# A change to a kernel

A Trainium2 kernel in raw Bass. Each change is traced through the code before it is run; then its result is given, and at the end why.

## The inputs

From the reference program:

~~~python
D_MODEL = 1024
BATCH = 1
SEQ = 256
DEPTH = 1
DEC_BATCH = 8
DEC_SEQ = 8
PAST_LEN = 2048
PAGE_SIZE = 128
DN_HEADS = 8
DN_DK = 128
DN_DV = 128
DN_CONV = 4
DN_CHUNK = 64
GM_WIDTH = 1024
GM_GROUPS = 8
GM_CHUNK = 128
N_EXPERTS = 32
TOP_K = 4
D_EXPERT = 1024
SWIGLU_LIMIT = 7.0
SWIGLU_ALPHA = 1.702
MOE_BLOCK = 128
PLE_DIM = 256
EPS = 1e-6
QK_W = DN_HEADS * DN_DK
V_W = DN_HEADS * DN_DV
QKV_W = 2 * QK_W + V_W
IN_SIZES = (QKV_W, DN_HEADS, DN_HEADS, V_W, GM_WIDTH, GM_WIDTH, D_MODEL, D_MODEL)
IN_COLS = sum(IN_SIZES)
kernel_name = 'hybrid_gdn_chunkmlp_moe_step'
~~~

The reference program's inputs, by name, type and shape:

~~~text
x_prompt: float32 [1, 256, 1024]
x_sample: float32 [8, 8, 1024]
state_delta: float32 [1, 8, 8, 128, 128]
state_conv: float32 [1, 8, 3, 3072]
p_prompt: float32 [1, 1, 256, 256]
p_sample: float32 [1, 8, 8, 256]
norm1_g: float32 [1, 1024]
w_in: float32 [1, 1024, 8208]
conv_w: float32 [1, 4, 3072]
a_log: float32 [1, 8]
dt_bias: float32 [1, 8]
dn_norm_g: float32 [1, 128]
w_proj_a: float32 [1, 1024, 1024]
gm_ln_g: float32 [1, 1024]
gm_ln_b: float32 [1, 1024]
gm_ws: float32 [1, 8, 128, 128]
gm_bs: float32 [1, 8, 128]
w_proj_b: float32 [1, 1024, 1024]
w_out: float32 [1, 1024, 1024]
norm2_g: float32 [1, 1024]
router_w: float32 [1, 1024, 32]
router_b: float32 [1, 32]
moe_w1: float32 [1, 32, 1024, 2048]
moe_b1: float32 [1, 32, 2048]
moe_w2: float32 [1, 32, 1024, 1024]
moe_b2: float32 [1, 32, 1024]
norm3_g: float32 [1, 1024]
ple_w: float32 [1, 256, 1024]
ple_gate_w: float32 [1, 1024, 1024]
final_norm_g: float32 [1024]
~~~

## The kernel

This version passes the check below. Parts that the changes do not touch are left out, as marked.

~~~python
from contextlib import ExitStack
import numpy as np
import concourse.bass as bass
from concourse import mybir
F32 = mybir.dt.float32
BF16 = mybir.dt.bfloat16
I32 = mybir.dt.int32
U32 = mybir.dt.uint32
ALU = mybir.AluOpType
ACT = mybir.ActivationFunctionType
AX = mybir.AxisListType
P = 128
D = 1024
KD = D // P
SEQ, DB, DS = 256, 8, 8
TOK = SEQ + DB * DS
TILES = ((0, 128), (128, 128), (256, 64))
H = 8
QKV = 3 * D
FT = QKV // P
TAPS = 4
G = 8
NE, TOPK = 32, 4
SLOTS = 64
MAXB = NE + TOK * TOPK // SLOTS
PLE = 256
EPS = 1e-6
LIMIT, ALPHA = 7.0, 1.702
COL_AB, COL_GATE, COL_U, COL_V, COL_MA, COL_MB = 3072, 3088, 4112, 5136, 6160, 7184
HB = 64
LEVELS = (7, 7, 3)
FAR = 16384.0
CONST = {}
# ... lines 34 to 58 left out
CONSTS = _constants()
NCONST = CONSTS.shape[1]
def hybrid_layer(nc, t):
    ctx = ExitStack()
    with ctx:
        sems = {}
        def sem(name):
            if name not in sems:
                sems[name] = ctx.enter_context(nc.semaphore(name))
            return sems[name]
        arena_words = 53000
        arena = ctx.enter_context(nc.sbuf_tensor("arena", [P, arena_words], F32))
        top = [0]
        def region(words):
            at = top[0]
            top[0] += words
            assert top[0] <= arena_words, top[0]
            return at
        def view(at, *dims):
            n = int(np.prod(dims))
            v = arena[:, at:at + n]
            if len(dims) == 1:
                return v
            names = "abcd"[:len(dims)]
            return v.rearrange(f"p ({' '.join(names)}) -> p {' '.join(names)}",
                               **{k: d for k, d in zip(names, dims)})
        UNIT = 4096
        slot_at = [region(UNIT) for _ in range(6)]
        FRONT_SLOTS = 2
# ... lines 88 to 96 left out
        small_at = region(1100)
        def cst(name, rows=P, cols=None):
            at, n = CONST[name]
            return arena[0:rows, cst_at + at:cst_at + at + (n if cols is None else cols)]
        ident = cst("ident")
# ... lines 102 to 112 left out
        ZW = 3 + SEQ + DB * (3 + DS)
        CW = ZW - 3
# ... lines 115 to 124 left out
        def heads(at):
            return view(at, H, P)
# ... lines 127 to 135 left out
        GR, S, S0x = [heads(big_at + i * 1024) for i in range(3)]
# ... lines 137 to 143 left out
        WT = view(scratch + 5120, G, P)
# ... lines 145 to 151 left out
        def small(*dims):
            n = int(np.prod(dims))
            v = view(sm[0], *dims) if len(dims) > 1 else arena[:, sm[0]:sm[0] + n]
            sm[0] += n
            assert sm[0] <= small_at + 1100
            return v
# ... lines 158 to 179 left out
        g1, g2, g3 = (colsT[:, 96 + 8 * i:104 + 8 * i] for i in range(3))
# ... lines 181 to 183 left out
        def moe(*dims):
            n = int(np.prod(dims))
            if mo[0] < big_at and mo[0] + n > v_at:
                mo[0] = big_at
            v = view(mo[0], *dims) if len(dims) > 1 else arena[:, mo[0]:mo[0] + n]
            mo[0] += n
            assert mo[0] <= small_at
            return v
        h2T = moe(KD, TOK)
        h2 = moe(3, D)
        rw = moe(KD, NE)
# ... lines 195 to 210 left out
        logitT = moe(TOK)
# ... lines 212 to 228 left out
        actT = moe(4, P)
        y_sb = moe(512)
        fng = view(slot_at[uslot3], D)
        ptok = view(slot_at[uslot3] + D, 3, PLE)
        pT = moe(2, TOK)
        h3T = h2T
        LAST_BANKS = (6, 0, 2)
        P_BANKS = (5, 3)
        PLE_BANKS = (4, 5, 6, 7, 2)
        ple_moved = y_sb[0:64]
        assert mo[0] <= small_at, (mo[0], small_at)
        ps = ctx.enter_context(nc.psum_tensor("ps", [P, 8, 512], F32))
        pj = [ps[:, 0, :], ps[:, 1, :]]
        def pair(b, n=P):
            return ps[:, b:b + 2, :].rearrange("p a (h c) -> p (a h) c", c=P)[:, :, 0:n]
        G01, G23, G45 = (lambda n=P: pair(2, n)), (lambda n=P: pair(4, n)), (lambda n=P: pair(6, n))
        def blocks64(bank):
            return ps[:, bank, :].rearrange("p (h c) -> p h c", c=HB)
        def fill_at_level(tt, lev):
            return 2 if (lev == 0) == (tt < 2) else 1
        def masks_before(tt):
            return sum(min(n, 6) for n in LEVELS[:tt])
        w_in = t["w_in"][0].rearrange("(k p) n -> p k n", p=P)
        chunk_src = [w_in[:, :, c * 512:(c + 1) * 512] for c in range(6)]
        for col in (COL_GATE, COL_U, COL_V, COL_MA, COL_MB):
            chunk_src += [w_in[:, :, col + c * 512:col + (c + 1) * 512] for c in range(2)]
        for name in ("w_proj_a", "w_proj_b", "w_out"):
            w = t[name][0].rearrange("(k p) n -> p k n", p=P)
            chunk_src += [w[:, :, c * 512:(c + 1) * 512] for c in range(2)]
        NCH = len(chunk_src)
        C_GATE, C_U, C_V, C_MA, C_MB, C_PA, C_PB, C_WO = 6, 8, 10, 12, 14, 16, 18, 20
        landed = [sem(f"weights_landed{s}") for s in range(6)]
        used = [sem(f"weights_used{s}") for s in range(6)]
        N_QKV, N_AB, N_GATE, N_U, N_V, N_MA, N_MB, N_YA, N_YB, N_WO, N_END = (
            0, 24, 25, 33, 41, 47, 55, 63, 71, 79, 85)
        free_at = [4 * (c + 1) for c in range(6)]
        for n0, per in ((N_GATE, 4), (N_U, 4), (N_V, 3), (N_MA, 4), (N_MB, 4), (N_YA, 4), (N_YB, 4), (N_WO, 3)):
            free_at += [n0 + per, n0 + 2 * per]
        proj_done = sem("projection_done")
        bank_free = [sem("projection_bank0_free"), sem("projection_bank1_free")]
        def bank_wait(pe, n):
            if n >= 2:
                pe.wait_ge(bank_free[n % 2], n // 2)
        def evacuated(eng, n):
            eng.wait_ge(bank_free[n % 2], n // 2 + 1)
        def chunk_wait(eng, c):
            eng.wait_ge(landed[c % FRONT_SLOTS], 16 * (c // FRONT_SLOTS + 1))
        before = [len([c for c in range(NCH) if c % FRONT_SLOTS == s]) for s in range(6)]
        uslot = [(u + 2) % 6 for u in range(6)]
        class Chain:
            def __init__(self, eng, s):
                self.eng, self.s, self.n = eng, s, 0
            def __call__(self, ins):
                self.n += 1
                ins.then_inc(self.s, 1)
            def wait(self):
                self.eng.wait_ge(self.s, self.n)
            def link(self, ins):
                self(ins)
                self.wait()
        block = ctx.enter_context(nc.Block())
        @block.sync
        def _(sp):
# ... lines 292 to 300 left out
            for c in range(FRONT_SLOTS):
                sp.dma_start(slots[c], chunk_src[c]).then_inc(landed[c], 16)
                if c == 0:
                    sp.dma_start(wab, w_in[:, :, COL_AB:COL_AB + 16]).then_inc(sem("ab_in"), 16)
                    sp.dma_start(alog, t["a_log"].broadcast_to([P, H])).then_inc(sem("ab_in"), 16)
                    sp.dma_start(dtb, t["dt_bias"].broadcast_to([P, H])).then_inc(sem("ab_in"), 16)
            def chunk(c):
                sp.wait_ge(proj_done, free_at[c - FRONT_SLOTS])
                sp.dma_start(slots[c % FRONT_SLOTS], chunk_src[c]).then_inc(landed[c % FRONT_SLOTS], 16)
# ... lines 310 to 313 left out
            for h in range(H):
# ... lines 315 to 322 left out
                for b in range(DB):
                    sp.dma_start(wnat8[DS * b:DS * b + DS, :, DS * b:DS * b + DS],
                                 t["gm_ws"][0, :, 0:DS, 0:DS].rearrange("g t s -> t g s")).then_inc(sem("mlp_in"), 16)
                sp.dma_start(lng, t["gm_ln_g"].broadcast_to([P, D])).then_inc(sem("mlp_in"), 16)
                sp.dma_start(lnb, t["gm_ln_b"].broadcast_to([P, D])).then_inc(sem("mlp_in"), 16)
                sp.dma_start(bsb.rearrange("p g t -> p (g t)"),
                             t["gm_bs"].rearrange("a g t -> a (g t)").broadcast_to([P, G * P])).then_inc(sem("mlp_in"), 16)
            sp.wait_ge(sem("S0_product"), 2 * H)
            sp.wait_ge(sem("stored"), 16)
            sp.dma_start(rw, t["router_w"][0].rearrange("(k p) e -> p k e", p=P)).then_inc(sem("router_in"), 16)
            sp.dma_start(rbias, t["router_b"].broadcast_to([P, NE])).then_inc(sem("router_in"), 16)
            sp.dma_start(b12[0:NE, 0:2 * D], t["moe_b1"][0]).then_inc(sem("router_in"), 16)
            sp.dma_start(b12[0:NE, 2 * D:3 * D], t["moe_b2"][0]).then_inc(sem("router_in"), 16)
# ... lines 336 to 341 left out
            def unit_src(e, u):
                if u < 4:
                    return t["moe_w1"][0, e, u * 256:(u + 1) * 256, :].rearrange("(k p) n -> p k n", p=P)
                return t["moe_w2"][0, e, (u - 4) * 512:(u - 3) * 512, :].rearrange("(k p) n -> p k n", p=P)
            def unit_dst(u):
                return slots[uslot[u]].rearrange("p k n -> p (k n)").rearrange("p (k n) -> p k n", k=2 if u < 4 else 4)
# ... lines 348 to 376 left out
            sp.dma_start(ptok[0:64, 2, :], t["p_sample"][0].rearrange("b s d -> (b s) d")).then_inc(sem("ple_in"), 16)
            sp.dma_start(fng, t["final_norm_g"].rearrange("(a d) -> a d", a=1).broadcast_to([P, D])).then_inc(sem("ple_in"), 16)
            for tt, (t0, tn) in enumerate(TILES):
                sp.wait_ge(sem("y_ready"), tt + 1)
# ... lines 381 to 385 left out
        def _(pool):
# ... lines 387 to 389 left out
            def fill_old(n):
                if n >= 3:
                    pool.wait_ge(sem("conv_done"), n - 2)
                    pool.wait_ge(sem("last3_done"), 2 * (n - 2))
                pool.wait_ge(sem("old_turned"), n // 4 + 1)
                zs = zpad[n % 3][:, 3 + SEQ:].rearrange("p (b j) -> p b j", b=DB)
                pool.tensor_copy(zs[:, :, 0:3], oldT[:, n, :].rearrange("p (b j) -> p b j", b=DB)).then_inc(sem("old_filled"), 1)
            def keep_last(n):
                evacuated(pool, n)
                zs = zpad[n % 3][:, 3 + SEQ:].rearrange("p (b j) -> p b j", b=DB)
                pool.tensor_copy(last3[:, n, 0:3], zpad[n % 3][:, SEQ:SEQ + 3]).then_inc(sem("last3_done"), 1)
                pool.tensor_copy(last3[:, n, 3:27].rearrange("p (b j) -> p b j", b=DB), zs[:, :, DS:DS + 3]).then_inc(sem("last3_done"), 1)
            fill_old(0)
            for n in range(FT):
# ... lines 404 to 412 left out
            def load_state(i):
                pool.dma_start(S0[i % 4], t["state_delta"][0, :, i % H].rearrange("b k v -> k b v")).then_inc(sem(f"S0_in{i % 4}"), 16)
# ... lines 415 to 474 left out
        def _(pe):
            def mm(out, lhsT, rhs, first, last):
                return pe.matmul(out, lhsT, rhs, start=first, stop=last, skip_group_check=True)
            pe.wait_ge(sem("consts_in"), 16)
            pe.wait_ge(sem("rows_loaded"), 16 * 6)
            pe.transpose(pj[1][:, 0:121], rows_in[0:121, :], ident[0:121, 0:121]).then_inc(sem("rows_turned"), 1)
            for g in range(6):
                for i in range(4):
                    f = 4 * g + i
                    m = pe.transpose(ps[:, 2 + g, 24 * i:24 * i + 24], sc_rows[0:24, f * P:(f + 1) * P], ident[0:24, 0:24])
                m.then_inc(sem("old_done"), 1)
            pe.wait_ge(sem("xn_ready"), 3)
            for k in range(KD):
                if k == 1:
                    pe.wait_ge(sem("cols_ready"), 1)
                elif k >= 2:
                    pe.wait_ge(sem(("hT_ready", "hT_odd_ready")[k % 2]), k // 2)
                for tt, (t0, tn) in enumerate(TILES):
                    m = pe.transpose(pj[k % 2][:, t0:t0 + tn], x[0:tn, tt, k * P:(k + 1) * P], ident[0:tn, 0:tn])
                m.then_inc(sem("hT_done"), 1)
            def features(n, c, m, rhs, ks=range(KD)):
                chunk_wait(pe, c)
                bank_wait(pe, n)
                for k in ks:
                    last = mm(pj[n % 2][:, 0:TOK], slots[c % FRONT_SLOTS][:, k, m * P:(m + 1) * P], rhs[:, k, :], k == 0, k == KD - 1)
                if k == KD - 1:
                    last.then_inc(proj_done, 1)
            def rows(n, c, tt, lhs, ks=range(KD)):
                t0, tn = TILES[tt]
                chunk_wait(pe, c)
                bank_wait(pe, n)
                if tt == 2:
                    for k in ks:
# ... lines 508 to 513 left out
                if k == KD - 1:
                    last.then_inc(proj_done, 1)
            pe.wait_ge(sem("hT_ready"), KD // 2)
            pe.wait_ge(sem("hT_odd_ready"), KD // 2)
            for n in range(FT):
                features(n, n // 4, n % 4, hT)
# ... lines 520 to 527 left out
            pe.wait_ge(sem("ab_in"), 48)
            bank_wait(pe, N_AB)
            for tt, (t0, tn) in enumerate(TILES):
                for k in range(KD):
# ... lines 532 to 540 left out
            def fill(halves=2):
                for _ in range(halves):
                    n, part = divmod(filled[0], 2)
                    filled[0] += 1
                    ks = range(KD // 2 * part, KD // 2 * (part + 1))
                    if n < N_V:
                        features(n, C_GATE + (n - N_GATE) // 4, (n - N_GATE) % 4, hT, ks)
                    elif n < N_MA:
                        rows(n, C_V + (n - N_V) // 3, (n - N_V) % 3, hT, ks)
                    else:
                        features(n, C_MA + (n - N_MA) // 4, (n - N_MA) % 4, hT, ks)
# ... lines 552 to 712 left out
                    m.then_inc(sem("mix_done"), 1)
            for i in range(6, 8):
                features(N_YA + i, C_PA + 1, i - 4, oT)
            pe.wait_ge(sem("us_ready"), 6)
            for i in range(8):
                features(N_YB + i, C_PB + i // 4, i % 4, uT)
            pe.wait_ge(sem("merged"), KD)
            for half in range(2):
                for tt in range(3):
                    rows(N_WO + 3 * half + tt, C_WO + half, tt, mixT)
            def select(value, tiles=(0, 1, 2)):
                pe.wait_ge(sem("psel_ready"), value)
                for tt in tiles:
                    tn = TILES[tt][1]
                    for g in range(2):
                        m = mm(ps[64 * g:64 * g + 64, 3, :], Psel[0:tn, tt, :], h2[0:tn, tt, 512 * g:512 * g + 512], tt == 0, tt == 2)
                if tt == 2:
                    m.then_inc(sem("sel_done"), 1)
            pe.wait_ge(sem("xn_ready"), 6)
            pe.wait_ge(sem("router_in"), 16 * 4)
            for k in range(KD):
                bank_wait(pe, N_END + k)
                for tt, (t0, tn) in enumerate(TILES):
                    m = pe.transpose(pj[(N_END + k) % 2][:, t0:t0 + tn], h2[0:tn, tt, k * P:(k + 1) * P], ident[0:tn, 0:tn])
                m.then_inc(sem("hT_done"), 1)
                for j in ([k - 1] if 0 < k < KD - 1 else [k - 1, k] if k else []):
                    evacuated(pe, N_END + j)
                    m = mm(ps[0:NE, 5, 0:TOK], rw[:, j, :], h2T[:, j, :], j == 0, j == KD - 1)
            m.then_inc(sem("logits_done"), 1)
            pe.wait_ge(sem("logitT_ready"), 1)
            for tt, (t0, tn) in enumerate(TILES):
                m = pe.transpose(ps[0:tn, 6, NE * tt:NE * tt + NE], logitT[0:NE, t0:t0 + tn], ident[0:NE, 0:NE])
            m.then_inc(sem("logits_done"), 1)
            pe.wait_ge(sem("mask_ready"), 1)
            for tt, (t0, tn) in enumerate(TILES):
                for s in range(tt + 1):
                    lhs = cst("before", tn, tn) if s == tt else cst("ones", P, tn)
                    m = mm(ps[0:tn, 3, NE * tt:NE * tt + NE], lhs, mask[0:TILES[s][1], s, :], s == 0, s == tt)
            for tt, (t0, tn) in enumerate(TILES):
                m = mm(ps[0:NE, 4, 0:1], mask[0:tn, tt, :], cst("ones", tn, 1), tt == 0, tt == 2)
            m.then_inc(sem("rank_done"), 1)
            pe.wait_ge(sem("blocks_ready"), 1)
            mm(ps[0:NE, 4, 8:9], cst("tri", NE, NE), cnt[0:NE, 4:5], True, True).then_inc(sem("through_done"), 1)
            pe.wait_ge(sem("rank_ready"), 3)
            for tt, (t0, tn) in enumerate(TILES):
                pe.transpose(ps[0:NE, 5, t0:t0 + tn], pos[0:tn, tt, :], ident[0:tn, 0:tn])
                m = pe.transpose(ps[0:NE, 6, t0:t0 + tn], gmat[0:tn, tt, :], ident[0:tn, 0:tn])
            m.then_inc(sem("rankT_done"), 1)
            select(1, (0, 1))
# ... lines 762 to 766 left out
            mm(ps[0:1, 4, 128:192], cst("eid", NE), Eb[0:NE, :], True, True)
            mm(ps[0:1, 4, 192:224], cnt[0:NE, 5:6], ident[0:NE, 0:NE], True, True).then_inc(sem("perblock_done"), 1)
            select(1, (2,))
            def turn_rows(value):
                pe.wait_ge(sem("xsel_ready"), value)
                for j in range(4):
                    m = pe.transpose(ps[:, 5, P * j:P * j + P], xsel[:, P * j:P * j + P], ident)
                m.then_inc(sem("xT_done"), 1)
            def combine(tt, y_value, free_value):
                t0, tn = TILES[tt]
                if tt == 0:
                    pe.wait_ge(sem("ysb_ready"), y_value)
                    pe.wait_ge(sem("pgT_ready"), y_value)
                pe.wait_ge(sem("comb_free"), free_value)
                for g in range(2):
                    m = mm(ps[:, 6 + g, :], PgT[64 * g:64 * g + 64, t0:t0 + P], y_sb[64 * g:64 * g + 64, :], True, True)
                m.then_inc(sem("comb_done"), 1)
# ... lines 784 to 857 left out
            def ple_products(n, bank, lhsT, weights, kn):
                tt = min(n // 2, 2)
                t0, tn = TILES[tt]
                for k in range(kn):
                    if tt < 2:
                        m = mm(ps[:, bank, :], lhsT[:, k, t0:t0 + tn], weights(k, n % 2), k == 0, k == kn - 1)
                    else:
                        for g in range(2):
                            m = mm(ps[64 * g:64 * g + 64, bank, :], lhsT[:, k, t0:t0 + tn], weights(k, g), k == 0, k == kn - 1)
                return m
            for n in range(5):
                if n == 2:
                    pe.wait_ge(sem("comb_free"), nb * 3 + 2)
                elif n == 4:
                    pe.wait_ge(sem("comb_free"), nb * 3 + 4)
                ple_products(n, PLE_BANKS[n], pT, lambda k, g: wp[:, k, 512 * g:512 * g + 512], 2).then_inc(sem("ple_done"), 1)
            pe.wait_ge(sem("xn_ready"), 9)
            for k in range(KD):
                if k >= 2:
                    pe.wait_ge(sem(("hT_ready", "hT_odd_ready")[k % 2]), KD // 2 + k // 2)
                for tt, (t0, tn) in enumerate(TILES):
                    m = pe.transpose(ps[:, k % 2, t0:t0 + tn], h2[0:tn, tt, k * P:(k + 1) * P], ident[0:tn, 0:tn])
                m.then_inc(sem("hT_done"), 1)
            pe.wait_ge(sem("hT_ready"), KD)
            pe.wait_ge(sem("hT_odd_ready"), KD)
            for half in range(2):
                pe.wait_ge(landed[uslot[half]], 16 * (before[uslot[half]] + NE + 1))
            for n in range(5):
                if n >= 2:
                    pe.wait_ge(sem("ple_sig_ready"), n - 1)
                ple_products(n, n % 2, h3T, lambda k, g: slots[uslot[g]][:, k, :], KD).then_inc(sem("ple_done"), 1)
        @block.scalar
        def _(act):
            ch = Chain(act, sem("act_chain"))
            ACTF = nc.scalar.activation
            def rms(tt, squares):
                tn = TILES[tt][1]
                ch.link(ACTF(squares[0:tn], x[0:tn, tt, :], ACT.Square, accum_out=ssq[0:tn, tt:tt + 1]))
                ACTF(rstd[0:tn, tt:tt + 1], ssq[0:tn, tt:tt + 1], ACT.Sqrt, bias=eps_col[0:tn], scale=1.0 / D).then_inc(sem("rms_ready"), 1)
            act.wait_ge(sem("zeroed"), 4)
            ACTF(warm, eps_col, ACT.Sqrt)
            act.wait_ge(sem("x_in"), 32)
            for tt in range(3):
                rms(tt, view(qkv_at + tt * D, D))
            act.wait_ge(sem("cols_ready"), 1)
            for k in range(0, KD, 2):
                act.wait_ge(sem("hT_done"), k + 1)
                ACTF(hT[:, k, :], pj[k % 2][:, 0:TOK], ACT.Copy, scale=g1[:, k:k + 1]).then_inc(sem("hT_ready"), 1)
            def silu_part(n):
                act.wait_ge(sem("conv_done"), n + 1)
                if n >= 2:
                    act.wait_ge(sem("silu_done"), 2 * (n - 1))
                ACTF(sg[n % 2][:, 0:CW], cv[n % 2][:, 0:CW], ACT.Sigmoid).then_inc(sem("sig_done"), 1)
            act.wait_ge(sem("pool_zeroed"), 3)
            for n in range(FT):
# ... lines 913 to 917 left out
                ACTF(zs[:, :, 3:3 + DS], pj[n % 2][:, SEQ:TOK].rearrange("p (b j) -> p b j", b=DB), ACT.Copy)
                ACTF(zpad[n % 3][:, 3:3 + SEQ], pj[n % 2][:, 0:SEQ], ACT.Copy).then_inc(bank_free[n % 2], 1)
                if n:
                    silu_part(n - 1)
                m = n - 4
                if 0 <= m < 2 * H:
                    act.wait_ge(sem("sumsq_done"), m + 1)
                    ACTF(rs[:, m, :], ps[:, 2 + m % 6, 0:TOK], ACT.Copy).then_inc(sem("ln_done"), 1)
            silu_part(FT - 1)
            act.wait_ge(sem("consts_in"), 16)
# ... lines 928 to 935 left out
            def keep(halves=2):
                for _ in range(halves):
# ... lines 938 to 942 left out
                    if N_V <= n < N_MA:
# ... lines 944 to 948 left out
                        else:
                            for g in range(2):
                                c0 = 512 * half + 256 * g
                                m = ACTF(vtok[0:64, 2, c0:c0 + 256], pj[n % 2][64 * g:64 * g + 64, 0:256], ACT.Copy)
                        m.then_inc(bank_free[n % 2], 1)
                    else:
                        dst = gateT if n < N_U else uT if n < N_V else maT if n < N_MB else mbT
                        i = (n - N_GATE) % 8 if n < N_V else (n - N_MA) % 8
                        ACTF(dst[:, i, :], pj[n % 2][:, 0:TOK], ACT.Copy).then_inc(bank_free[n % 2], 1)
            ch(ACTF(rs, rs, ACT.Ln, bias=cst("eps")))
            keep()
            ch.wait()
            ACTF(rs[:, 0:H], rs[:, 0:H], ACT.Exp, bias=cst("qscale"), scale=-0.5).then_inc(sem("rs_ready"), 1)
            keep()
            ACTF(rs[:, H:2 * H], rs[:, H:2 * H], ACT.Exp, scale=-0.5).then_inc(sem("rs_ready"), 1)
            act.wait_ge(sem("gce_ready"), 1)
            ch(ACTF(dcol, dcol, ACT.Exp))
# ... lines 966 to 969 left out
            for tt, (t0, tn) in enumerate(TILES):
# ... lines 971 to 986 left out
                for lev in range(LEVELS[tt]):
                    i = L0 + lev
                    if lev == 6:
# ... lines 990 to 992 left out
                        act.wait_ge(sem("W_done"), i + 1)
                        ACTF(Wd[64:128], blocks64(6)[64:128], ACT.Copy).then_inc(sem("W_ready"), 1)
                    elif lev:
                        act.wait_ge(sem("W_done"), i + 1)
                        ACTF(Wd[0:tn], blocks64(6)[0:tn], ACT.Copy).then_inc(sem("W_ready"), 1)
                    keep(fill_at_level(tt, lev))
                if tt == 1:
                    keep()
                keep(1)
                if tt < 2:
                    act.wait_ge(sem("r_done"), tt + 1)
                    ACTF(r[0:tn], G45()[0:tn], ACT.Copy).then_inc(sem("r_ready"), 1)
                    keep()
                else:
# ... lines 1007 to 1012 left out
                act.wait_ge(sem("u_done"), tt + 1)
                ACTF(W[0:tn], G01()[0:tn], ACT.Copy).then_inc(sem("u_ready"), 1)
                keep(4)
                act.wait_ge(sem("sumsq_done"), 2 * H + tt + 1)
                ACTF(rT[:, :, 0:tn], G01(tn), ACT.Ln, bias=cst("eps"), scale=1.0 / P).then_inc(sem("ln_done"), 1)
                act.wait_ge(sem("ln_done"), 2 * H + tt + 1)
                ACTF(rT[:, :, 0:tn], rT[:, :, 0:tn], ACT.Exp, scale=-0.5).then_inc(sem("rs_ready"), 1)
                if tt < 2:
                    keep()
            def spread_u(h):
                if h >= 3:
                    act.wait_ge(sem("S0_product"), 2 * (h - 1))
                for b in range(4):
                    m = ACTF(XT[0:64, b, :], W[0:64, h, :], ACT.Copy, scale=cst("seq4", 64)[:, b:b + 1])
                m.then_inc(sem("uexp_odd_ready"), 1)
            act.wait_ge(sem("u_ready"), 3)
            spread_u(1)
            act.wait_ge(sem("o_normed"), 3)
            ACTF(sgm, gateT, ACT.Sigmoid).then_inc(sem("branch_sig_ready"), 1)
            spread_u(3)
            keep()
            ACTF(maT, maT, ACT.Sigmoid).then_inc(sem("branch_sig_ready"), 1)
            keep(3)
            spread_u(5)
            spread_u(7)
            assert left[0] == 2 * N_YA
            for n in (N_YA - 1, N_YA - 2):
                evacuated(act, n)
            ACTF(mbT, mbT, ACT.Sigmoid).then_inc(sem("branch_sig_ready"), 1)
            for tt, (t0, tn) in enumerate(TILES):
                act.wait_ge(sem("vc_ready"), tt + 1)
                ch.link(ACTF(squares[0:tn], vtok[0:tn, tt, :], ACT.Square, accum_out=mvar[0:tn, tt:tt + 1]))
            ACTF(mrs, mvar, ACT.Sqrt, bias=cst("eps"), scale=1.0 / D).then_inc(sem("ln_std_ready"), 1)
            for tt in range(3):
                evacuated(act, N_WO + 3 + tt)
                rms(tt, h2[:, tt, :])
            for k in range(0, KD, 2):
                n = N_END + k
                act.wait_ge(sem("hT_done"), KD + k + 1)
                ACTF(h2T[:, k, :], pj[n % 2][:, 0:TOK], ACT.Copy, scale=g2[:, k:k + 1]).then_inc(bank_free[n % 2], 1)
            act.wait_ge(sem("top_ready"), 1)
            ACTF(gates[:, :, 0:TOPK], gates[:, :, 0:TOPK], ACT.Exp).then_inc(sem("gexp_ready"), 1)
            def rows_out(value):
                act.wait_ge(sem("sel_done"), value)
                ACTF(xsel, ps[:, 3, :], ACT.Copy).then_inc(sem("xsel_ready"), 1)
            rows_out(1)
            act.wait_ge(sem("tables_ready"), 1)
            nb = act.value_load(tab[0:1, 96 + NE - 1:96 + NE], min_val=1, max_val=MAXB)
            with act.Fori(0, nb) as b:
                act.wait_ge(sem("glu_gate_ready"), b + 1)
                ACTF(s_sb, g_sb, ACT.Sigmoid, scale=ALPHA).then_inc(sem("glu_sig_ready"), 1)
                rows_out(b + 2)
                act.wait_ge(sem("actT_done"), b + 1)
                ACTF(actT.rearrange("p j c -> p (j c)"), ps[:, 4, :], ACT.Copy).then_inc(sem("actT_ready"), 1)
                act.wait_ge(sem("y_done"), b + 1)
                ACTF(y_sb, ps[:, 2, :], ACT.Copy).then_inc(sem("ysb_ready"), 1)
                act.wait_ge(sem("pgT_done"), b + 2)
                ACTF(PgT[:, 0:TOK], ps[:, 4, 0:TOK], ACT.Copy).then_inc(sem("pgT_ready"), 1)
            act.wait_ge(sem("pT_done"), 1)
            for k in range(2):
                ACTF(pT[:, k, :], ps[:, P_BANKS[k], 0:TOK], ACT.Copy).then_inc(sem("pT_ready"), 1)
            for tt in range(3):
                act.wait_ge(sem("comb_free"), nb * 3 + 2 + tt)
                rms(tt, h2[:, tt, :])
            for k in range(0, KD, 2):
                act.wait_ge(sem("hT_done"), 2 * KD + k + 1)
                ACTF(h3T[:, k, :], ps[:, k % 2, 0:TOK], ACT.Copy, scale=g3[:, k:k + 1]).then_inc(sem("hT_ready"), 1)
            for n in range(5):
                act.wait_ge(sem("ple_done"), 5 + n + 1)
                if n >= 2:
                    act.wait_ge(sem("ple_added"), n - 1)
                ACTF([g_sb, u_sb][n % 2], ps[:, n % 2, :], ACT.Sigmoid).then_inc(sem("ple_sig_ready"), 1)
                if n % 2 or n == 4:
                    tt = n // 2
                    act.wait_ge(sem("ple_added"), n + 1)
                    rms(tt, h2[:, tt, :])
        @block.vector
        def _(dve):
            ch = Chain(dve, sem("dve_chain"))
            TT, TS, STT = dve.tensor_tensor, dve.tensor_scalar, dve.scalar_tensor_tensor
            def over_heads(ap, rows, n):
                return ap.rearrange("p (a c) -> p a c", a=1).broadcast_to([rows, H, n])
            dve.memset(eps_col, EPS).then_inc(sem("zeroed"), 1)
            dve.memset(mvar, 1.0).then_inc(sem("zeroed"), 1)
            dve.memset(msum, 0.0).then_inc(sem("zeroed"), 1)
            dve.memset(ab, 0.0).then_inc(sem("zeroed"), 1)
            def normalise(k, tt, dst):
                tn = TILES[tt][1]
                dve.wait_ge(sem("rms_ready"), 3 * (k - 1) + tt + 1)
                ch.link(dve.reciprocal(rstd[0:tn, tt:tt + 1], rstd[0:tn, tt:tt + 1]))
                TS(dst[0:tn, tt, :], x[0:tn, tt, :], rstd[0:tn, tt:tt + 1], None, ALU.mult).then_inc(sem("xn_ready"), 1)
            for tt in range(3):
                if tt == 2:
                    dve.wait_ge(sem("rows_turned"), 1)
                    dve.tensor_copy(colsT[:, 0:121], pj[1][:, 0:121]).then_inc(sem("cols_ready"), 1)
                normalise(1, tt, x)
            dve.wait_ge(sem("cols_ready"), 1)
            for k in range(1, KD, 2):
                dve.wait_ge(sem("hT_done"), k + 1)
                TS(hT[:, k, :], pj[k % 2][:, 0:TOK], g1[:, k:k + 1], None, ALU.mult).then_inc(sem("hT_odd_ready"), 1)
            for g in range(6):
                dve.wait_ge(sem("old_done"), g + 1)
                dve.tensor_copy(oldT[:, 4 * g:4 * g + 4, :], ps[:, 2 + g, 0:96].rearrange("p (f j) -> p f j", f=4)).then_inc(sem("old_turned"), 1)
            def samples(w):
                return w[:, 3 + SEQ:3 + SEQ + DB * (3 + DS)].rearrange("p (b j) -> p b j", b=DB)[:, :, 0:DS]
            def silu_mul(n):
                dve.wait_ge(sem("sig_done"), n + 1)
                TT(qkvT[:, n, 0:SEQ], cv[n % 2][:, 0:SEQ], sg[n % 2][:, 0:SEQ], ALU.mult).then_inc(sem("silu_done"), 1)
                TT(qkvT[:, n, SEQ:TOK].rearrange("p (b j) -> p b j", b=DB), samples(cv[n % 2]), samples(sg[n % 2]),
                   ALU.mult).then_inc(sem("silu_done"), 1)
# ... lines 1123 to 1139 left out
            ch(dve.tensor_copy(ab[0:64, 2, :], pj[0][0:64, 32:48]))
            dve.tensor_copy(ab[:, 0:2, :], pj[0][:, 0:32].rearrange("p (a c) -> p a c", a=2)).then_inc(bank_free[0], 1)
            evacuated(dve, N_AB)
            ch.wait()
            def wide8(ap):
                return ap.rearrange("p (a c) -> p a c", a=1).broadcast_to([P, 3, 8])
# ... lines 1146 to 1167 left out
            for tt, (t0, tn) in enumerate(TILES):
# ... lines 1169 to 1175 left out
                TT(X[0:tn, :, 0:tn], over_heads(tri, tn, tn),
                   gg[0:tn, tt, :].rearrange("p (a c) -> p a c", c=1).broadcast_to([tn, H, tn]), ALU.mult).then_inc(sem("RH_ready"), 1)
                dve.wait_ge(sem("GR_ready"), tt + 1)
                if tt:
# ... lines 1180 to 1200 left out
                for lev in range(LEVELS[tt]):
# ... lines 1202 to 1208 left out
                    elif lev == 6:
                        dve.wait_ge(sem("DT_done"), i - tt)
                        TS(XT[0:64, :, HB:], blocks64(4)[0:64], -1.0, None, ALU.mult).then_inc(sem("XT_ready"), 1)
                    else:
                        if not last:
# ... lines 1214 to 1259 left out
            def merge_a(i):
                n = N_YA + i
                dve.wait_ge(proj_done, n + 1)
                dve.wait_ge(sem("gated_ready"), 1)
                dve.wait_ge(sem("branch_sig_ready"), 2)
                TT(mixT[:, i, :], maT[:, i, :], pj[n % 2][:, 0:TOK], ALU.mult).then_inc(bank_free[n % 2], 1)
            for h in range(H):
                dve.wait_ge(sem(f"S0_in{h % 4}"), 16 * (3 + h // 4))
# ... lines 1268 to 1284 left out
            for tt, (t0, tn) in enumerate(TILES):
                TS(vtok[0:tn, tt, :], vtok[0:tn, tt, :], msum[0:tn, tt:tt + 1], None, ALU.subtract).then_inc(sem("vc_ready"), 1)
            def norm_v(tt):
                tn = TILES[tt][1]
                if tt == 0:
                    dve.wait_ge(sem("ln_std_ready"), 1)
                    ch.link(dve.reciprocal(mrs, mrs))
                    dve.wait_ge(sem("mlp_in"), 16 * 12)
                    dve.wait_ge(sem("vc_ready"), 3)
                ch.link(STT(vtok[0:tn, tt, :], vtok[0:tn, tt, :], mrs[0:tn, tt:tt + 1], lng[0:tn], ALU.mult, ALU.mult))
                TT(vtok[0:tn, tt, :], vtok[0:tn, tt, :], lnb[0:tn], ALU.add).then_inc(sem("vnorm_ready"), 1)
# ... lines 1296 to 1325 left out
            for i in range(8):
# ... lines 1327 to 1331 left out
                if i >= 2:
                    dve.wait_ge(sem("merged"), i - 1)
                TT(tmp, mbT[:, i, :], pj[n % 2][:, 0:TOK], ALU.mult).then_inc(bank_free[n % 2], 1)
                evacuated(dve, n)
                TT(mixT[:, i, :], mixT[:, i, :], tmp, ALU.add).then_inc(sem("merged"), 1)
            dve.wait_ge(sem("x_in"), 64)
            dve.wait_ge(sem("vnorm_ready"), 3)
            dve.wait_ge(sem("merged"), KD)
            for half in range(2):
                for tt, (t0, tn) in enumerate(TILES):
                    n = N_WO + 3 * half + tt
                    dve.wait_ge(proj_done, n + 1)
                    if tt < 2:
                        xa = x[:, tt, 512 * half:512 * half + 512]
                        TT(xa, xa, pj[n % 2], ALU.add).then_inc(bank_free[n % 2], 1)
                    else:
                        xa, xb = (x[0:64, 2, 512 * half + 256 * g:512 * half + 256 * g + 256] for g in range(2))
                        ch.link(dve.tensor_copy(moved, pj[n % 2][64:128, 0:256]))
                        ch.link(TT(xb, xb, moved, ALU.add))
                        TT(xa, xa, pj[n % 2][0:64, 0:256], ALU.add).then_inc(bank_free[n % 2], 1)
                    if half and tt:
                        normalise(2, tt - 1, h2)
            normalise(2, 2, h2)
            def pick(column):
                for tt, (t0, tn) in enumerate(TILES):
                    m = TS(Psel[0:tn, tt, :], cst("slot", tn, SLOTS), column(tt, tn), None, ALU.is_equal)
                m.then_inc(sem("psel_ready"), 1)
            for k in range(1, KD, 2):
                n = N_END + k
                dve.wait_ge(sem("hT_done"), KD + k + 1)
                TS(h2T[:, k, :], pj[n % 2][:, 0:TOK], g2[:, k:k + 1], None, ALU.mult).then_inc(bank_free[n % 2], 1)
            ch(dve.memset(logit[:, 2, :], 0.0))
            dve.memset(y_sb, 0.0).then_inc(sem("ysb_ready"), 1)
            dve.memset(PgT, 0.0).then_inc(sem("pgT_ready"), 1)
            dve.wait_ge(sem("router_in"), 16 * 4)
            ex = cst("expert")
            dve.wait_ge(sem("logits_done"), 1)
            dve.tensor_copy(logitT[0:NE], ps[0:NE, 5, 0:TOK]).then_inc(sem("logitT_ready"), 1)
            dve.wait_ge(sem("logits_done"), 2)
            ch.wait()
            ch(TT(logit[0:64, 2, :], ps[0:64, 6, 2 * NE:3 * NE], rbias[0:64], ALU.add))
            ch.link(TT(logit[:, 0:2, :], ps[:, 6, 0:2 * NE].rearrange("p (t e) -> p t e", e=NE),
                       rbias.rearrange("p (a e) -> p a e", a=1).broadcast_to([P, 2, NE]), ALU.add))
            for tt in range(3):
                ch(dve.max(top8[:, tt, :], logit[:, tt, :]))
            ch.wait()
            TT(gates[:, :, 0:TOPK], top8[:, :, 0:TOPK], top8[:, :, 0:1].broadcast_to([P, 3, TOPK]), ALU.subtract).then_inc(sem("top_ready"), 1)
            for tt in range(3):
                ch(dve.max_index(idx8[:, tt, :].bitcast(U32), top8[:, tt, :], logit[:, tt, :]))
            ch.wait()
            ch.link(dve.tensor_copy(idxf, idx8.bitcast(U32)))
            def choices(ap):
                return ap.rearrange("p (t k e) -> p t k e", t=3, k=TOPK)
            ch.link(TT(choices(chosen), ex.rearrange("p (t k e) -> p t k e", t=1, k=1).broadcast_to([P, 3, TOPK, NE]),
                       idxf[:, :, 0:TOPK].rearrange("p t (k e) -> p t k e", e=1).broadcast_to([P, 3, TOPK, NE]), ALU.is_equal))
            dve.tensor_reduce(mask, choices(chosen).rearrange("p t k e -> p t e k"), AX.X, ALU.add).then_inc(sem("mask_ready"), 1)
            dve.wait_ge(sem("gexp_ready"), 1)
# ... lines 1389 to 1399 left out
            ch.link(dve.tensor_reduce(cnt[q, 9:10], cnt[q, 0:4], AX.X, ALU.add))
            TS(cnt[q, 4:5], cnt[q, 9:10], 1.0, None, ALU.add).then_inc(sem("blocks_ready"), 1)
            for tt, (t0, tn) in enumerate(TILES):
                R = slice(0, tn)
# ... lines 1404 to 1419 left out
            dve.wait_ge(sem("rankT_done"), 1)
            TS(posT[q], ps[q, 5, 0:TOK], cnt[q, 7:8], None, ALU.add).then_inc(sem("rankT_ready"), 1)
            dve.tensor_copy(gmT[q], ps[q, 6, 0:TOK]).then_inc(sem("rankT_ready"), 1)
            dve.wait_ge(sem("perblock_done"), 1)
            for tt, (t0, tn) in enumerate(TILES):
                R = slice(0, tn)
# ... lines 1426 to 1433 left out
            def rows_turned(value):
                dve.wait_ge(sem("xT_done"), value)
                TT(xselT.rearrange("p (g j) s -> p g j s", g=2), ps[:, 5, :].rearrange("p (j g s) -> p g j s", j=4, g=2),
                   g2.rearrange("p (g j a) -> p g j a", g=2, a=1).broadcast_to([P, 2, 4, SLOTS]), ALU.mult).then_inc(sem("xselT_ready"), 1)
            rows_turned(1)
            with dve.Fori(0, nb) as b:
                dve.wait_ge(sem("pgT_done"), b + 1)
                dve.tensor_copy(Ebc[0:96, :], Eb3[0:96, bass.ds(b, 1)].broadcast_to([96, SLOTS])).then_inc(sem("ebc_ready"), 1)
                for tt, (t0, tn) in enumerate(TILES):
                    m = TS(Pg[0:tn, tt, :], cst("slot", tn), posb[0:tn, tt, bass.ds(b, 1)], gateb[0:tn, tt, bass.ds(b, 1)], ALU.is_equal, ALU.mult)
# ... lines 1444 to 1449 left out
                    TT(x[0:tn, tt, :], x[0:tn, tt, :], ps[0:tn, 6:8, :].rearrange("p a c -> p (a c)"), ALU.add).then_inc(sem("comb_free"), 1)
                dve.wait_ge(sem("hid_done"), b + 1)
                TS(g_sb, ps[:, 0, :], LIMIT, None, ALU.min).then_inc(sem("glu_gate_ready"), 1)
                TS(u_sb, ps[:, 1, :], LIMIT, -LIMIT, ALU.min, ALU.max).then_inc(sem("hid_free"), 1)
                dve.wait_ge(sem("hid_free"), b + 2)
                STT(u_sb, u_sb, 1.0, g_sb, ALU.add, ALU.mult).then_inc(sem("glu_up_ready"), 1)
                dve.wait_ge(sem("glu_up_ready"), b + 1)
                dve.wait_ge(sem("glu_sig_ready"), b + 1)
                TT(a_sb, u_sb, s_sb, ALU.mult).then_inc(sem("act_ready"), 1)
                rows_turned(b + 2)
            for tt, (t0, tn) in enumerate(TILES):
                dve.wait_ge(sem("comb_done"), nb * 3 + tt + 1)
                dve.wait_ge(sem("comb_free"), nb * 3 + 1)
                b0 = LAST_BANKS[tt]
                TT(x[0:tn, tt, :], x[0:tn, tt, :], ps[0:tn, b0:b0 + 2, :].rearrange("p a c -> p (a c)"), ALU.add).then_inc(sem("comb_free"), 1)
            for tt in range(3):
                normalise(3, tt, h2)
            for k in range(1, KD, 2):
                dve.wait_ge(sem("hT_done"), 2 * KD + k + 1)
                TS(h3T[:, k, :], ps[:, k % 2, 0:TOK], g3[:, k:k + 1], None, ALU.mult).then_inc(sem("hT_odd_ready"), 1)
            for n in range(5):
                tt = min(n // 2, 2)
                tn = TILES[tt][1]
                dve.wait_ge(sem("ple_sig_ready"), n + 1)
                dve.wait_ge(sem("ple_done"), n + 1)
                s_ = [g_sb, u_sb][n % 2]
                ch.link(TT(s_, s_, ps[:, PLE_BANKS[n], :], ALU.mult))
                if tt < 2:
                    xa = x[:, tt, 512 * (n % 2):512 * (n % 2) + 512]
                    TT(xa, xa, s_, ALU.add).then_inc(sem("ple_added"), 1)
                else:
                    xa, xb = x[0:64, 2, 0:512], x[0:64, 2, 512:1024]
                    ch(dve.tensor_copy(ple_moved, s_[64:128]))
                    ch.link(TT(xa, xa, s_[0:64], ALU.add))
                    TT(xb, xb, ple_moved, ALU.add).then_inc(sem("ple_added"), 1)
                if n % 2 or n == 4:
                    dve.wait_ge(sem("rms_ready"), 10 + tt)
                    ch.link(dve.reciprocal(rstd[0:tn, tt:tt + 1], rstd[0:tn, tt:tt + 1]))
                    STT(x[0:tn, tt, :], x[0:tn, tt, :], rstd[0:tn, tt:tt + 1], fng[0:tn], ALU.mult, ALU.mult).then_inc(sem("y_ready"), 1)
INS = ("x_prompt", "x_sample", "state_delta", "state_conv", "p_prompt", "p_sample", "norm1_g", "w_in", "conv_w",
# ... lines 1490 to 1492 left out
OUTS = (("out_yp", (1, SEQ, D)), ("out_ys", (DB, DS, D)), ("out_sd_p", (1, 1, H, P, P)), ("out_sc_p", (1, 1, TAPS - 1, QKV)),
        ("out_sd_s", (1, DB, H, P, P)), ("out_sc_s", (1, DB, TAPS - 1, QKV)), ("out_gv", (1, DB, DS, D)))
def kernel(**inputs):
# ... lines 1496 to 1499 left out
    for name in INS:
        a = np.ascontiguousarray(inputs[name])
        arrays[f"in_{name}"] = a
        tensors[name] = nc.dram_tensor(f"in_{name}", a.shape, mybir.dt.from_np(a.dtype), kind="ExternalInput").ap()
    arrays["in_consts"] = CONSTS
    tensors["consts"] = nc.dram_tensor("in_consts", CONSTS.shape, F32, kind="ExternalInput").ap()
    for name, shape in OUTS:
        tensors[name] = nc.dram_tensor(name, shape, F32, kind="ExternalOutput").ap()
# ... lines 1508 to 1511 left out
~~~

## The check

Each version is built for the chip and then run in the instruction-level simulator with its race detector on. The run must end, and the outputs must be finite and agree with the reference within bounds. A version can fail by a data race, a semaphore race, a deadlock, NaN or inf, wrong values, a read of memory that it has not written, or a refusal by the build. The simulator fills memory that was never written with NaN and refuses most reads of bytes that still belong to an earlier tile.

## Change 1, to the kernel above

~~~diff
--- before.py
+++ after.py
@@ -244,6 +244,8 @@
         G01, G23, G45 = (lambda n=P: pair(2, n)), (lambda n=P: pair(4, n)), (lambda n=P: pair(6, n))
         def blocks64(bank):
             return ps[:, bank, :].rearrange("p (h c) -> p h c", c=HB)
+        def h2T_bank(k):
+            return ps[:, 2 + k // 2, SEQ * (k % 2):SEQ * (k % 2) + SEQ]
         def fill_at_level(tt, lev):
             return 2 if (lev == 0) == (tt < 2) else 1
         def masks_before(tt):
@@ -728,16 +730,22 @@
                         m = mm(ps[64 * g:64 * g + 64, 3, :], Psel[0:tn, tt, :], h2[0:tn, tt, 512 * g:512 * g + 512], tt == 0, tt == 2)
                 if tt == 2:
                     m.then_inc(sem("sel_done"), 1)
-            pe.wait_ge(sem("xn_ready"), 6)
+            pe.wait_ge(sem("xn_ready"), 5)
             pe.wait_ge(sem("router_in"), 16 * 4)
             for k in range(KD):
-                bank_wait(pe, N_END + k)
-                for tt, (t0, tn) in enumerate(TILES):
-                    m = pe.transpose(pj[(N_END + k) % 2][:, t0:t0 + tn], h2[0:tn, tt, k * P:(k + 1) * P], ident[0:tn, 0:tn])
+                for tt, (t0, tn) in enumerate(TILES[:2]):
+                    m = pe.transpose(h2T_bank(k)[:, t0:t0 + tn], h2[0:tn, tt, k * P:(k + 1) * P], ident)
                 m.then_inc(sem("hT_done"), 1)
-                for j in ([k - 1] if 0 < k < KD - 1 else [k - 1, k] if k else []):
-                    evacuated(pe, N_END + j)
-                    m = mm(ps[0:NE, 5, 0:TOK], rw[:, j, :], h2T[:, j, :], j == 0, j == KD - 1)
+            for k in range(KD):
+                pe.wait_ge(sem(("hT_ready", "hT_odd_ready")[k // 2 % 2]), KD // 2 + k // 4 * 2 + k % 2 + 1)
+                mm(ps[0:NE, 7, 0:SEQ], rw[:, k, :], h2T[:, k, 0:SEQ], k == 0, k == KD - 1)
+            pe.wait_ge(sem("xn_ready"), 6)
+            for k in range(KD):
+                m = pe.transpose(ps[:, 6, 64 * k:64 * k + 64], h2[0:64, 2, k * P:(k + 1) * P], ident[0:64, 0:64])
+            m.then_inc(sem("hT_done"), 1)
+            pe.wait_ge(sem("hT_odd_ready"), KD + 1)
+            for k in range(KD):
+                m = mm(ps[0:NE, 7, SEQ:TOK], rw[:, k, :], h2T[:, k, SEQ:TOK], k == 0, k == KD - 1)
             m.then_inc(sem("logits_done"), 1)
             pe.wait_ge(sem("logitT_ready"), 1)
             for tt, (t0, tn) in enumerate(TILES):
@@ -874,12 +882,12 @@
             pe.wait_ge(sem("xn_ready"), 9)
             for k in range(KD):
                 if k >= 2:
-                    pe.wait_ge(sem(("hT_ready", "hT_odd_ready")[k % 2]), KD // 2 + k // 2)
+                    pe.wait_ge(sem(("hT_ready", "hT_odd_ready")[k % 2]), KD + k % 2 + k // 2)
                 for tt, (t0, tn) in enumerate(TILES):
                     m = pe.transpose(ps[:, k % 2, t0:t0 + tn], h2[0:tn, tt, k * P:(k + 1) * P], ident[0:tn, 0:tn])
                 m.then_inc(sem("hT_done"), 1)
-            pe.wait_ge(sem("hT_ready"), KD)
-            pe.wait_ge(sem("hT_odd_ready"), KD)
+            pe.wait_ge(sem("hT_ready"), KD + KD // 2)
+            pe.wait_ge(sem("hT_odd_ready"), KD + 1 + KD // 2)
             for half in range(2):
                 pe.wait_ge(landed[uslot[half]], 16 * (before[uslot[half]] + NE + 1))
             for n in range(5):
@@ -1043,13 +1051,16 @@
                 act.wait_ge(sem("vc_ready"), tt + 1)
                 ch.link(ACTF(squares[0:tn], vtok[0:tn, tt, :], ACT.Square, accum_out=mvar[0:tn, tt:tt + 1]))
             ACTF(mrs, mvar, ACT.Sqrt, bias=cst("eps"), scale=1.0 / D).then_inc(sem("ln_std_ready"), 1)
+            def turned(ks):
+                for k in ks:
+                    act.wait_ge(sem("hT_done"), KD + k // 2 * 2 + 2)
+                    ACTF(h2T[:, k, 0:SEQ], h2T_bank(k), ACT.Copy, scale=g2[:, k:k + 1]).then_inc(sem("hT_ready"), 1)
             for tt in range(3):
+                if tt == 2:
+                    turned((0, 1))
                 evacuated(act, N_WO + 3 + tt)
                 rms(tt, h2[:, tt, :])
-            for k in range(0, KD, 2):
-                n = N_END + k
-                act.wait_ge(sem("hT_done"), KD + k + 1)
-                ACTF(h2T[:, k, :], pj[n % 2][:, 0:TOK], ACT.Copy, scale=g2[:, k:k + 1]).then_inc(bank_free[n % 2], 1)
+            turned((4, 5))
             act.wait_ge(sem("top_ready"), 1)
             ACTF(gates[:, :, 0:TOPK], gates[:, :, 0:TOPK], ACT.Exp).then_inc(sem("gexp_ready"), 1)
             def rows_out(value):
@@ -1075,7 +1086,7 @@
                 act.wait_ge(sem("comb_free"), nb * 3 + 2 + tt)
                 rms(tt, h2[:, tt, :])
             for k in range(0, KD, 2):
-                act.wait_ge(sem("hT_done"), 2 * KD + k + 1)
+                act.wait_ge(sem("hT_done"), 2 * KD + 1 + k + 1)
                 ACTF(h3T[:, k, :], ps[:, k % 2, 0:TOK], ACT.Copy, scale=g3[:, k:k + 1]).then_inc(sem("hT_ready"), 1)
             for n in range(5):
                 act.wait_ge(sem("ple_done"), 5 + n + 1)
@@ -1349,24 +1360,29 @@
                         ch.link(dve.tensor_copy(moved, pj[n % 2][64:128, 0:256]))
                         ch.link(TT(xb, xb, moved, ALU.add))
                         TT(xa, xa, pj[n % 2][0:64, 0:256], ALU.add).then_inc(bank_free[n % 2], 1)
-                    if half and tt:
-                        normalise(2, tt - 1, h2)
+                    if half and tt < 2:
+                        normalise(2, tt, h2)
+            def turned(ks):
+                for k in ks:
+                    dve.wait_ge(sem("hT_done"), KD + k // 2 * 2 + 2)
+                    TS(h2T[:, k, 0:SEQ], h2T_bank(k), g2[:, k:k + 1], None, ALU.mult).then_inc(sem("hT_odd_ready"), 1)
+            turned((2, 3, 6))
             normalise(2, 2, h2)
+            turned((7,))
+            dve.wait_ge(sem("hT_done"), 2 * KD + 1)
+            TT(h2T[:, :, SEQ:TOK], ps[:, 6, :].rearrange("p (k s) -> p k s", k=KD),
+               g2.rearrange("p (k a) -> p k a", a=1).broadcast_to([P, KD, DB * DS]), ALU.mult).then_inc(sem("hT_odd_ready"), 1)
             def pick(column):
                 for tt, (t0, tn) in enumerate(TILES):
                     m = TS(Psel[0:tn, tt, :], cst("slot", tn, SLOTS), column(tt, tn), None, ALU.is_equal)
                 m.then_inc(sem("psel_ready"), 1)
-            for k in range(1, KD, 2):
-                n = N_END + k
-                dve.wait_ge(sem("hT_done"), KD + k + 1)
-                TS(h2T[:, k, :], pj[n % 2][:, 0:TOK], g2[:, k:k + 1], None, ALU.mult).then_inc(bank_free[n % 2], 1)
             ch(dve.memset(logit[:, 2, :], 0.0))
             dve.memset(y_sb, 0.0).then_inc(sem("ysb_ready"), 1)
             dve.memset(PgT, 0.0).then_inc(sem("pgT_ready"), 1)
             dve.wait_ge(sem("router_in"), 16 * 4)
             ex = cst("expert")
             dve.wait_ge(sem("logits_done"), 1)
-            dve.tensor_copy(logitT[0:NE], ps[0:NE, 5, 0:TOK]).then_inc(sem("logitT_ready"), 1)
+            dve.tensor_copy(logitT[0:NE], ps[0:NE, 7, 0:TOK]).then_inc(sem("logitT_ready"), 1)
             dve.wait_ge(sem("logits_done"), 2)
             ch.wait()
             ch(TT(logit[0:64, 2, :], ps[0:64, 6, 2 * NE:3 * NE], rbias[0:64], ALU.add))
@@ -1465,7 +1481,7 @@
             for tt in range(3):
                 normalise(3, tt, h2)
             for k in range(1, KD, 2):
-                dve.wait_ge(sem("hT_done"), 2 * KD + k + 1)
+                dve.wait_ge(sem("hT_done"), 2 * KD + 1 + k + 1)
                 TS(h3T[:, k, :], ps[:, k % 2, 0:TOK], g3[:, k:k + 1], None, ALU.mult).then_inc(sem("hT_odd_ready"), 1)
             for n in range(5):
                 tt = min(n // 2, 2)
~~~

### Trace

1. The hunks, in order:
   - New helper `h2T_bank(k)`: bank 2 + k//2, columns 256·(k%2) to +256, so banks 2 to 5.
   - PE router block: waits `xn_ready` 5, transposes tiles 0 and 1 into banks 2 to 5, logits to bank 7, sample tile into bank 6, nine `hT_done` increments. The `bank_wait` and `evacuated` waits go.
   - PE final block: new thresholds on `hT_ready` and `hT_odd_ready`.
   - ACT: `turned((0, 1))` before the tile 2 rms and `turned((4, 5))` after; they increment `hT_ready`, not `bank_free`.
   - ACT h3T: `hT_done` threshold plus 1.
   - DVE: `normalise(2, tt, h2)` for tt < 2 moves one trip earlier; `turned((2, 3, 6))`, `turned((7,))` and one wide TT for the samples; logit copy from bank 7.
   - DVE h3T: `hT_done` threshold plus 1.

2. Count `hT_done`. The front transposes give 8. The router block gives 8 for k = 0..7 and one for the samples, total 17. Readers wait `KD + k // 2 * 2 + 2`: k=0,1 at 10, k=2,3 at 12, k=4,5 at 14, k=6,7 at 16. The sample reader waits 17. The final block starts from 17; its k=0 reader waits 2·8+1+0+1 = 18 and k=7 waits 25. All match, and only PE increments it.

3. Count `hT_ready`. ACT gives 4 in front, then k=0,1,4,5 as 5,6,7,8. `hT_odd_ready` from DVE: 4 in front, k=2,3,6,7 as 5,6,7,8, samples 9. PE waits `KD // 2 + k // 4 * 2 + k % 2 + 1`: k=0 is hT_ready 5, k=1 is 6, k=2 odd 5, k=3 odd 6, k=4 hT_ready 7, k=5 is 8, k=6 odd 7, k=7 odd 8. Each value belongs to the producer of that k. Each semaphore has one incrementing engine, and ACT and DVE are strict FIFO by the Trainium skill's TensorE page.

4. Final block thresholds. Even k: `KD + k // 2`, so k=2 waits 9, the h3T k=0 copy after 8. Odd k: `KD + 1 + k // 2`, so k=3 waits 10, the first after 9; k=7 waits 12, meaning k=5 done. The closing waits are 12 and 13, equal to 8+4 and 9+4. No reused bank is overwritten early.

5. Could the new order deadlock? DVE at n=82 evacuates, then `normalise(2, 0, h2)` waits `rms_ready` 4. ACT's rms(0) needs `evacuated(act, 82)`, bank 0 at 42; n = 0, 2, .., 82 give 42. At n=83, bank 1 at 42 is reached likewise, and `xn_ready` becomes 5. PE's rows at n=84 wait for bank 0 at 42, already met, so PE reaches its transposes. ACT at tt=2 waits `hT_done` 10, which needs xn 5 and `router_in` 64 only.

6. Continuing: DVE handles n=84 (`proj_done` 85), and ACT's `evacuated(act, 84)` needs 43, given by that TT. DVE's `turned((2, 3, 6))` waits at most 16; PE's eight transpose groups contain no wait between them, so 16 arrives. Then `normalise(2, 2, h2)` waits `rms_ready` 6, from ACT rms(2), behind `turned((0, 1))` only. DVE's k=7 copy needs 16. PE's logits need ACT k=4,5, which wait 14, then xn 6, then sample transposes give 17. DVE answers with odd 9. There is no cycle.

7. Does the removed `bank_free` accounting leave a reader short? Eight increments for N_END.. vanish together with the printed waits `bank_wait(pe, N_END + k)` and `evacuated(pe, N_END + j)`. Printed waits use n up to 84, all still met. Banks 0 and 1 are next written by the expert products; `xn_ready` 6 follows DVE's last read of pj at n=84 on DVE's queue. Lines 784 to 857 are left out; no printed line there waits on `bank_free`.

8. Bank conflicts. The PSUM page warns that two engines in one bank and quadrant collide even on different bytes. Bank 2 holds k=0,1: its reader waits 10, after both transposes, so PE has left it. Bank 3 waits 12, bank 4 waits 14, bank 5 waits 16. ACT reads banks 2 and 4, DVE 3 and 5, so they never share. Bank 6 is read by DVE at 17 while PE stands at `hT_odd_ready` 9; then PE writes bank 7 and touches 6 again after `logitT_ready`. Bank 7 is read after `logits_done` 1.

9. Were banks 2 to 7 quiet earlier? PE's wait on xn 5 orders it after DVE's work up to n=83 and, through `rms_ready` 5, after ACT's earlier work. Earlier PSUM readers on both queues stand before these, including the `merged` stage. Pool cannot read PSUM.

10. Accumulation flags. The prompt group in bank 7 starts at k=0 and ends at k=7 before the sample group begins with start on columns 256 to 320. The second start clears bits of quadrant 0 but not data, and the first group adds nothing more. The columns stay intact. Transposes in one bank accumulate nothing.

11. SBUF: who else touches h2T when ACT writes k=0,1 early? The gate `hT_done` 10 lies behind every N_WO matmul on PE, and MATMULs complete in program order, so PE's earlier readers of hT, whose place h2T takes, are finished. The `router_in` wait still holds the earlier gate on stores. Concurrent work includes DVE at n=84, on x and `moved`, and PE reading h2 tiles 0 and 1. The placement of `moved` is in a left-out line; nothing printed puts it inside h2T.

12. h2 itself: tile 0 is normalised after n=82, but `rms(0, h2[:, 0, :])` already wrote squares into that tile at the same gate. ACT's squares for tile 2 and PE's reads of tiles 0 and 1 are disjoint, and the PE read of tile 2 waits xn 6. Both halves of x for a tile are added before its rms: half 0 ran earlier, half 1 just before.

13. Operands and coverage. The sample TT takes bank 6 as [128, 8, 64], one PSUM input, and g2 broadcast in SBUF; fp32 output is h2T columns 256 to 320. The k sets {0,1,4,5} and {2,3,6,7} cover all eight for columns 0 to 256. Each h2T word is written before the logits read it. Bank use: 2·256 = 512 and 8·64 = 512 columns, exactly one bank each.

14. Weighing: counts, cycle, banks and flags all close. The riskiest new access is ACT's early write of h2T k=0,1 beside DVE's n=84 work; its closure for PE readers is `act.wait_ge(sem("hT_done"), KD + k // 2 * 2 + 2)`, with the unseen place of `moved` as the remaining doubt. The forecast is a pass.

Verdict before the run: it passes the check (chance of passing: 84 in 100).

### Result

The version passed the check.

## Why change 1 passed

A near version failed with a data race:

~~~text
PsumBankConflict: PSUM bank conflict (core 0): Activation READ(ps) and the earlier PE WRITE(ps) both use PSUM bank 2, partitions 0-31, and nothing orders them: the earlier instruction is PE instruction #1703 and engine Activation is only synchronized with PE instructions through #1701.
Prior Instruction I-2720 :  PE Matmult out=[dt.float32@ps_set+1408:[[4096, 128], [1, 128]]] in=[dt.float32@arena_set+24576:[[53000, 128], [1, 128]], dt.float32@arena_set+32811:[[53000, 128], [1, 128]]] start_tensor_calc=True stop_tensor_calc=True is_transpose=True tile_size=(128, 128) tile_position=(0, 0)  update:S[hT_done]++1
[cut]
~~~

From that version to this one:

~~~diff
--- before.py
+++ after.py
@@ -738,5 +738,5 @@
                 m.then_inc(sem("hT_done"), 1)
             for k in range(KD):
-                pe.wait_ge(sem(("hT_ready", "hT_odd_ready")[k % 2]), KD // 2 + k // 2 + 1)
+                pe.wait_ge(sem(("hT_ready", "hT_odd_ready")[k // 2 % 2]), KD // 2 + k // 4 * 2 + k % 2 + 1)
                 mm(ps[0:NE, 7, 0:SEQ], rw[:, k, :], h2T[:, k, 0:SEQ], k == 0, k == KD - 1)
             pe.wait_ge(sem("xn_ready"), 6)
@@ -1054,12 +1054,12 @@
             def turned(ks):
                 for k in ks:
-                    act.wait_ge(sem("hT_done"), KD + k + 1)
+                    act.wait_ge(sem("hT_done"), KD + k // 2 * 2 + 2)
                     ACTF(h2T[:, k, 0:SEQ], h2T_bank(k), ACT.Copy, scale=g2[:, k:k + 1]).then_inc(sem("hT_ready"), 1)
             for tt in range(3):
                 if tt == 2:
-                    turned((0, 2))
+                    turned((0, 1))
                 evacuated(act, N_WO + 3 + tt)
                 rms(tt, h2[:, tt, :])
-            turned((4, 6))
+            turned((4, 5))
             act.wait_ge(sem("top_ready"), 1)
             ACTF(gates[:, :, 0:TOPK], gates[:, :, 0:TOPK], ACT.Exp).then_inc(sem("gexp_ready"), 1)
@@ -1365,7 +1365,7 @@
             def turned(ks):
                 for k in ks:
-                    dve.wait_ge(sem("hT_done"), KD + k + 1)
+                    dve.wait_ge(sem("hT_done"), KD + k // 2 * 2 + 2)
                     TS(h2T[:, k, 0:SEQ], h2T_bank(k), g2[:, k:k + 1], None, ALU.mult).then_inc(sem("hT_odd_ready"), 1)
-            turned((1, 3, 5))
+            turned((2, 3, 6))
             normalise(2, 2, h2)
             turned((7,))
~~~

The riskiest spot is a PSUM bank shared by two turned blocks. `h2T_bank(k)` puts k and k+1 (k even) in one bank, and PE has no wait between its groups, so it may still be writing k+1 while k is read. The line that holds is `act.wait_ge(sem("hT_done"), KD + k // 2 * 2 + 2)` and its DVE twin: 10, 12, 14, 16, each reached only when both blocks are in.

The near version waited `KD + k + 1`, which is 9 for k=0. Its message names a PE transpose at word 1408 = 2·512 + 384, that is bank 2, columns 384 to 511: the second tile of k=1, with the `hT_done` increment. Activation was synchronized only through #1701, which fits the last transpose of k=0, two instructions before #1703.

The near version also split by parity, so ACT read k=0 and DVE k=1 from bank 2. Here ACT has k=0,1,4,5 (banks 2, 4) and DVE 2,3,6,7 (banks 3, 5); PE's logit waits follow that split. Whether the parity split alone fails was not run. The rule, bank by quadrant and not by address, is in the Trainium skill's PSUM page and in the message.

On a chip. No chip run of this version is shown, and a pass in the simulator leaves that open.

The trace in hindsight. The forecast was right. Step 8 decided it: readers wait 10, 12, 14, 16, and ACT and DVE never meet in a bank. Steps 2 to 4 recount correctly: 17 `hT_done` after the router block, `hT_ready` 8, `hT_odd_ready` 9, closing waits 12 and 13. Step 5's 42 and step 6's 43 for bank 0 also hold. Step 7's "Banks 0 and 1 are next written by the expert products" rests on left-out lines, as does step 11's placement of `moved`; the pass shows only that neither led to a fault in the simulator.

To carry over. When two blocks are packed into one PSUM bank and quadrant with no PE wait for the reader between them, check that each reader's threshold covers the last PE write of both blocks, and that ACT and DVE are not both reading it unordered.
